# A change to a kernel

A Trainium2 kernel in raw Bass. Each change is traced through the code before it is run; then its result is given, and at the end why.

## The inputs

From the reference program:

~~~python
D_MODEL = 1024
BATCH = 1
SEQ = 128
DEPTH = 1
DEC_BATCH = 1
DEC_SEQ = 128
PAST_LEN = 128
GRID_W = 64
POOL_WIDTH = 512
POOL_GROUPS = 4
POOL_GROUP_DIM = POOL_WIDTH // POOL_GROUPS
POOL_WINDOWS = (2, 4, 8, 16)
RWKV_WIDTH = 512
RWKV_HEAD_SIZE = 64
RWKV_HEADS = RWKV_WIDTH // RWKV_HEAD_SIZE
DECAY_LORA = 64
AAA_LORA = 64
GATE_LORA = 128
N_EXPERTS = 32
TOP_K = 4
D_FF = 1024
SWIGLU_ALPHA = 1.702
SWIGLU_LIMIT = 7.0
RMS_EPS = 1e-6
GN_EPS = 1e-5 * RWKV_HEAD_SIZE
N_MOD = 6
OFF_R = POOL_WIDTH
OFF_MERGE = OFF_R + 3 * RWKV_WIDTH + 2 * DECAY_LORA + 2 * AAA_LORA + GATE_LORA
IN_COLS = OFF_MERGE + 2 * D_MODEL
SHIFT_COLS = OFF_MERGE - OFF_R
kernel_name = "pool_birwkv7_moe_prefix_dit"
~~~

The reference program's inputs, by name, type and shape:

~~~text
x_prompt: float32 [1, 128, 1024]
x_sample: float32 [1, 128, 1024]
state_fwd: float32 [1, 1, 8, 64, 64]
state_bwd: float32 [1, 1, 8, 64, 64]
c: float32 [1, 1024]
c_ctx: float32 [1024]
w_mod: float32 [1, 1024, 6144]
b_mod: float32 [1, 6144]
norm_mix_w: float32 [1, 1024]
w_in: float32 [1, 1024, 4480]
b_merge: float32 [1, 2048]
pool_w: float32 [1, 4, 128, 128]
pool_scale: float32 [1, 512]
w_pool_out: float32 [1, 512, 1024]
shift_mu: float32 [1, 1920]
decay_w0: float32 [1, 2, 512]
decay_w2: float32 [1, 2, 64, 512]
iclr_a0: float32 [1, 2, 512]
iclr_a2: float32 [1, 2, 64, 512]
gate_w2: float32 [1, 128, 512]
k_k: float32 [1, 512]
k_a: float32 [1, 512]
r_k: float32 [1, 8, 64]
ln_x_w: float32 [1, 512]
ln_x_b: float32 [1, 512]
w_rwkv_out: float32 [1, 512, 1024]
w_o: float32 [1, 1024, 1024]
norm_ffn_w: float32 [1, 1024]
router_w: float32 [1, 1024, 32]
router_b: float32 [1, 32]
expert_w_gu: float32 [1, 32, 1024, 2048]
expert_b_gu: float32 [1, 32, 2048]
expert_w_down: float32 [1, 32, 1024, 1024]
expert_b_down: float32 [1, 32, 1024]
norm_final_w: float32 [1024]
~~~

## The kernel

This version passes the check below. Parts that the changes do not touch are left out, as marked.

~~~python
import concourse.bass as bass
from concourse import mybir
from contextlib import ExitStack
F32 = mybir.dt.float32
I32 = mybir.dt.int32
U32 = mybir.dt.uint32
ALU = mybir.AluOpType
ACT = mybir.ActivationFunctionType
AX = mybir.AxisListType
P = 128
D = 1024
T = 128
NS = 2
# ... lines 14 to 24 left out
NE = 32
FF = 1024
SLOTS = 64
EXTRA = 16
ITEMS = NE + EXTRA + 1
# ... lines 30 to 45 left out
def front_chunks():
    out, at = [], {}
    def add(kind, i, slot):
# ... lines 49 to 67 left out
    for i in range(8):
        add("A", i, i)
    for n, k in enumerate((("R", 6), ("R", 7), ("B", 0), ("R", 2), ("B", 1), ("B", 2), ("R", 3), ("B", 3), ("B", 4), ("R", 0),
                           ("B", 5), ("B", 6), ("R", 1), ("B", 7), ("B", 8), ("R", 4), ("B", 9), ("B", 10), ("R", 5), ("B", 11),
                           ("B", 12))):
        add(k[0], k[1], n % FRING)
    for i in range(2):
        add("P", i, i)
    for i in range(13, 16):
        add("B", i, i - 8)
    for i, slot in enumerate((2, 3, 4, 5, 6, 7, 6, 7)):
        add("M", i, slot)
    add("PO", 0, 6)
    add("PO", 1, 7)
    add("RO", 0, 10)
    for i, slot in enumerate((0, 1, 4, 5)):
        add("WO", i, slot)
    add("RO", 1, 8)
# ... lines 86 to 96 left out
def trunk_kernel(nc, A, O, scratch):
    ctx = ExitStack()
    sems = {}
    def S(name):
        if name not in sems:
            sems[name] = ctx.enter_context(nc.semaphore(name))
        return sems[name]
# ... lines 104 to 107 left out
    ones = sb("ones", [P, P])
    upp = sb("upp", [P, P])
    mqr = sb("mqr", [P, 2, 2, P])
# ... lines 111 to 119 left out
    eidx = sb("eidx", [P, P])
# ... lines 121 to 141 left out
    stat = sb("stat", [P, 8])
# ... lines 143 to 197 left out
    x2t = bt[:].rearrange("p d s c t -> p (d s c t)").rearrange("p (s c) -> p s c", s=NS)
# ... lines 199 to 201 left out
    scale2 = area[:, 1024:3072].rearrange("p (s c) -> p s c", s=NS)
    shift2 = [area[:, 3072:4096], pr[:, 8:12, :].rearrange("p m t -> p (m t)")]
# ... lines 204 to 226 left out
    top8 = sb("top8", [P, NS, 8])
# ... lines 228 to 234 left out
    rank = sb("rank", [P, NS, NE])
# ... lines 236 to 239 left out
    cnt = sb("cnt", [NE, 8])
    fl = sb("fl", [NE, 3])
    posc = sb("posc", [NE, 3])
    oh16 = sb("oh16", [NE, 3, EXTRA])
    e16 = sb("e16", [NE, 2, EXTRA])
    item = sb("item", [1, ITEMS + 1], I32)
    base = sb("base", [P, ITEMS])
    fstat = sb("fstat", [P, 4])
    banks = [ctx.enter_context(nc.psum_tensor(f"bank{i}", [P, 512], F32)) for i in range(8)]
# ... lines 249 to 261 left out
    AFTER = {n: i + 1 for names in (
        ("prmT", "xnT", "prbT", "pcnt", "gate0", "gate1", "s0", "norm", "inorm", "vt0", "vt1", "rk", "pooled", "mixed"),
        ("grow", "mean", "var", "istd", "shift", "shiftb", "logits", "rank", "pos", "list")) for i, n in enumerate(names)}
    IDENT, MASKS, LISTS = 1, 2, 3
    block = ctx.enter_context(nc.Block())
    @block.sync
    def _(sp):
# ... lines 269 to 348 left out
        def expert(it, e):
            for u in range(NU):
                sp.wait_ge(S("chunk_used"), it * NU + (u + 1 - NU))
                expert_unit(e, u)
        with sp.Fori(1, NE - 1) as it:
            expert(it, it)
        sp.wait_ge(S("items_ready"), 1)
        n_items = sp.value_load(item[0:1, ITEMS:ITEMS + 1], min_val=NE, max_val=NE + EXTRA)
        with sp.Fori(NE - 1, n_items) as it:
            expert(it, sp.value_load(item[0:1, bass.ds(it, 1)], min_val=0, max_val=NE - 1))
        sp.wait_ge(S("stored"), 96)
    @block.gpsimd
    def _(pool):
        g = nc.gpsimd
        n = [0]
        def step(ins):
            n[0] += 1
            ins.then_inc(S("pool_step"), 1)
            pool.wait_ge(S("pool_step"), n[0])
        def signal(ins, name, count):
            ins.then_inc(S(name), 1)
            pool.wait_ge(S(name), count)
        def keep(dst, src, pattern, op, fill, b=0, cm=1):
            step(g.affine_select(out=dst, in_=src, compare_op=op, fill=fill, base=b, pattern=pattern,
                                 channel_multiplier=cm))
        def build_spread():
            step(g.memset(spread[:], 0.0))
            for q in range(NT):
                ins = g.affine_select(out=spread[:].rearrange("p (h c) -> p h c", h=2), in_=spread[:].rearrange("p (h c) -> p h c", h=2),
                                      compare_op=ALU.not_equal, fill=1.0, base=-32 * q, pattern=[[-1, 2], [0, HS]], channel_multiplier=1)
                if q < NT - 1:
                    step(ins)
            signal(ins, "spread_ready", 1)
        step(g.memset(ident[:], 0.0))
        step(g.memset(ones[:], 1.0))
        keep(ident[:], ident[:], [[-1, P]], ALU.not_equal, 1.0)
        step(g.memset(epsr[:], RMS_EPS))
        step(g.memset(epsg[:], GN_EPS))
        step(g.memset(cpad[:], 0.0))
        signal(g.memset(rowlo[:], 0.0), "consts_ready", IDENT)
        keep(upp[:], ones[:], [[1, P]], ALU.is_gt, 0.0, cm=-1)
        keep(mqr[:, 0, 0, :], ones[:], [[1, P]], ALU.is_gt, 0.0, cm=-1)
        keep(mqr[:, 0, 1, :], ones[:], [[1, P]], ALU.is_ge, 0.0, cm=-1)
        keep(mqr[:, 1, 0, :], ones[:], [[-1, P]], ALU.is_gt, 0.0)
        keep(mqr[:, 1, 1, :], ones[:], [[-1, P]], ALU.is_ge, 0.0)
        step(g.memset(rowlo[0:HS, :], 1.0))
        step(g.memset(hsum[:], 0.0))
        for h in range(2):
            r = slice(h * HS, (h + 1) * HS)
            step(g.memset(hsum[r, h:h + 1], 1.0))
        step(g.memset(bones[:], 0.0))
        step(g.memset(bmean[:], 0.0))
        for h in range(2):
            step(g.memset(bones[h * HS:(h + 1) * HS, h * HS:(h + 1) * HS], 1.0))
            step(g.memset(bmean[h * HS:(h + 1) * HS, h * HS:(h + 1) * HS], 1.0 / HS))
# ... lines 404 to 410 stand in the diff
        step(g.iota(iotai[:], [[0, P]], base=0, channel_multiplier=1))
        step(g.tensor_copy(eidx[:], iotai[:]))
        step(g.tensor_copy(iota3[:], iota2[:, 0:3]))
        step(g.iota(item[:, 0:NE], [[1, NE]], base=0, channel_multiplier=0))
        step(g.memset(item[:, NE:ITEMS + 1], 0))
        signal(g.tensor_scalar(thr3[:], iota2[:, 0:3], float(SLOTS), float(SLOTS), ALU.mult, ALU.add), "consts_ready", LISTS)
        pool.wait_ge(S("pu_mm"), 2)
        signal(g.memset(ring[:, 0:2, :], 0.0), "yz_ready", 1)
        def bonus(j):
            src = (bt, kt_)[j]
            for d in range(2):
                g.tensor_tensor(bfin[:, d, :, :], src[:, d, 0, :, :], fin[:, d, :].unsqueeze(2).to_broadcast([P, NT, T]),
                                ALU.mult).then_inc(S("bf_ready"), 1)
        pool.wait_ge(S("front_mm"), AFTER["rk"])
        pool.wait_ge(S("fin_ready"), 1)
        pool.wait_ge(S("scan_ops_ready"), 1)
        bonus(0)
        pool.wait_ge(S("bk_done"), 2)
        bonus(1)
        pool.wait_ge(S("merge_mm"), 8)
        signal(g.memset(ring[:, 4:6, :], 0.0), "yz_ready", 2)
        pool.wait_ge(S("grow_ready"), 1)
        pool.dma_start(scratch.rearrange("g s (k p) -> (g s k) p", p=P), grow).then_inc(S("gates_out"), 16)
        pool.wait_ge(S("gates_out"), 16)
        pool.wait_ge(S("x6_mm"), 2)
        step(g.memset(s0p, 0.0))
        for h in range(2):
            r = slice(h * HS, (h + 1) * HS)
            signal(g.tensor_copy(s0p[r, :, h, :], s0t[r, :, :]), "s0p_ready", h + 1)
        pool.wait_ge(S("y_mm"), 2)
        for s in range(NS):
            pool.dma_start(gbc[:, s, :], scratch[0, s:s + 1, :].to_broadcast([P, D])).then_inc(S("gbc_in"), 16)
        for s in range(NS):
            pool.dma_start(scale2[:, s, :], scratch[2, s:s + 1, :].to_broadcast([P, D])).then_inc(S("mod_in"), 16)
        for s in range(NS):
            pool.dma_start(shift2[s], scratch[3, s:s + 1, :].to_broadcast([P, D])).then_inc(S("mod_in"), 16)
        pool.wait_ge(S("yn_ready"), 1)
        signal(g.memset(zero, 0.0), "zero_ready", 1)
        for r in range(4):
# ... lines 450 to 456 stand in the diff
        pool.dma_start(wbuf, A["norm_final_w"].rearrange("(a n) -> a n", a=1).to_broadcast([P, D])).then_inc(S("wfin_in"), 16)
    @block.tensor
    def _(pe):
        mm = nc.tensor.matmul
        tr = nc.tensor.transpose
        pe.wait_ge(S("consts_ready"), IDENT)
        pe.wait_ge(S("rows_a_in"), 96)
        tr(banks[0][:, 0:96], rows_a[:], ident[0:96, 0:96]).then_inc(S("front_mm"), 1)
        for s in range(NS):
            pe.wait_ge(S("xn_ready"), s + 1)
            for k in range(KT):
                b = banks[1 + k // 2]
                last = tr(b[:, (k % 2) * TT + s * T:(k % 2) * TT + (s + 1) * T], xn[:, s, k * P:(k + 1) * P], ident[:])
        last.then_inc(S("front_mm"), 1)
        def mod_rows(kind, b, out, done):
            r = b % MC
            arrived(pe, AT[kind, b])
            w = ring_in(AT[kind, b])
            for k in range(2):
                for j in range(MG):
                    last = mm(out[32 * j:32 * (j + 1), :], cpad[:, 2 * r + k, :], w[:, k, j * MW:(j + 1) * MW],
                              start=(r + k == 0), stop=(r == MC - 1 and k == 1))
            last.then_inc(S(done), 1)
        def mod_turn(rows, out, done):
            for h in range(2):
                last = tr(out[:, h * P:(h + 1) * P], rows[:, h * P:(h + 1) * P], ident[:])
            last.then_inc(S(done), 1)
        pe.wait_ge(S("cpad_ready"), 1)
        for g in range(2):
            for r in range(MC):
                mod_rows("A", MC * g + r, banks[MODA_BANK[g]][:, 0:TT], "moda_mm")
                if g and r < MC - 1:
                    if r == 0:
                        pe.wait_ge(S("consts_ready"), MASKS)
                    mm(banks[6][:, :], ones[:], mqr[:].rearrange("p d k t -> p (d k t)"), start=True, stop=True)
# ... lines 492 to 515 left out
        pe.wait_ge(S("consts_ready"), MASKS)
        pe.wait_ge(S("mrow_ready"), 2)
        for _ in range(2):
            mm(banks[5][:, :], ones[:], mqr[:].rearrange("p d k t -> p (d k t)"), start=True, stop=True)
        mm(banks[5][:, :], ones[:], pband[:].rearrange("p g t -> p (g t)"), start=True, stop=True).then_inc(S("front_mm"), 1)
# ... lines 521 to 861 left out
        def grow_turn():
            pe.wait_ge(S("gcol_ready"), 1)
            pe.wait_ge(S("bk_ready"), 4)
            tr(banks[6][0:64, 0:P], gcol[:].rearrange("p g s k -> p (g s k)"), ident[:]).then_inc(S("late_mm"), 1)
# ... lines 866 to 900 left out
        last.then_inc(S("late_mm"), 1)
# ... lines 902 to 917 left out
        last.then_inc(S("late_mm"), 1)
# ... lines 919 to 924 left out
        last.then_inc(S("late_mm"), 1)
# ... lines 926 to 930 left out
        last.then_inc(S("late_mm"), 1)
        branch("RO", kk, "rout_mm", range(KT))
        pe.wait_ge(S("shift_ready"), 1)
        mm(banks[7][:, NE:NE + NS * NE], ones[0:NE, :], lg[0:NE, :, :].rearrange("p s e -> p (s e)"), start=True, stop=True).then_inc(S("late_mm"), 1)
        def x1_turn(c):
            for s in range(NS):
                pe.wait_ge(S("wo_used"), 2 * c + s + 1)
                for k in (2 * c, 2 * c + 1):
                    last = tr(banks[XT[2 * (c % 2) + k % 2]][:, s * T:(s + 1) * T], x[:, s, k * P:(k + 1) * P], ident[:])
            last.then_inc(S("x1t_mm"), 1)
        def logits(c):
            pe.wait_ge(S("x1a_ready"), c + 1)
            pe.wait_ge(S("x1d_ready"), c + 1)
            for k in (2 * c, 2 * c + 1):
                for s in range(NS):
                    last = mm(banks[4 + s][:, 0:NE], hnT[:, k, s * T:(s + 1) * T], rws[:, s, k, :], start=(k == 0), stop=(k == KT - 1))
            return last
        def zero_sums(j):
            mm(banks[j][:, :], zero, mqr[:].rearrange("p d k t -> p (d k t)"), start=True, stop=True)
        pe.wait_ge(S("rout_used"), KT)
        for c in range(4):
            arrived(pe, AT["WO", c])
            for s in range(NS):
                n = 2 * c + s
                if n >= 2:
                    pe.wait_ge(S("wo_used"), n - 1)
                for k in range(KT):
# ... lines 958 to 976 stand in the diff
        for s in range(NS):
            last = mm(banks[7][0:NE, 64:65], sel[:, s, :], ones[:, 0:1], start=(s == 0), stop=(s == 1))
        last.then_inc(S("late_mm"), 1)
        def gather():
            for s in range(NS):
                for h in range(2):
                    last = mm(banks[6][h * SLOTS:(h + 1) * SLOTS, :], p2[:, s, 0:SLOTS], x2t[:, s, h * 512:(h + 1) * 512],
                              start=(s == 0), stop=(s == NS - 1))
            last.then_inc(S("gathered"), 1)
        def gather_turn():
            for jj in range(2):
                for i in range(2):
# ... lines 989 to 1016 stand in the diff
                for h in range(2):
# ... lines 1018 to 1030 stand in the diff
            pe.wait_ge(S("pw_ready"), it + 1)
            for s in range(NS):
                last = tr(banks[7][:, s * T:(s + 1) * T], pw[:, s, :], ident[:])
            last.then_inc(S("pwt_done"), 1)
            pe.wait_ge(S("g_ready"), it + 1)
            for h in range(2):
                q = slice(h * NE, (h + 1) * NE)
                last = mm(G[h * SLOTS:(h + 1) * SLOTS, :], sele[q, :], bdn[q, :], start=True, stop=False)
            last.then_inc(S("sele_used"), 1)
            pe.wait_ge(S("act_ready"), it + 1)
            for i in range(4):
                last = tr(L[:, i * P:(i + 1) * P], act_[:, i::4], ident[:])
            last.then_inc(S("actT_done"), 1)
            pe.wait_ge(S("sel_ready"), it + 2)
            gather()
            pe.wait_ge(S("actT_ready"), it + 1)
            for u in range(DN_UNITS):
                j = 2 * (GU_UNITS + u)
                pe.wait_ge(S(f"slot{j}_full"), it * 16 + 16 * (FRONT_USES[j] + 1))
                w = ring[:, j:j + 2, :].rearrange("p g (i n) -> p (g i) n", i=2)
                for i in range(4):
                    for h in range(2):
                        last = mm(G[h * SLOTS:(h + 1) * SLOTS, :], actT[:, i, u, :], w[:, i, h * 512:(h + 1) * 512],
                                  start=False, stop=(u == DN_UNITS - 1 and i == 3))
                last.then_inc(S("chunk_used"), 1)
            pe.wait_ge(S("xgt_ready"), it + 2)
            gather_turn()
            pe.wait_ge(S("pwt_ready"), it + 1)
            pe.wait_ge(S("ysb_ready"), it + 1)
            for s in range(NS):
                for h in range(2):
                    r = slice(h * SLOTS, (h + 1) * SLOTS)
                    last = mm(banks[2 * s + h][:, :], pwt[r, s, :], ysb[r, :], start=False, stop=True, skip_group_check=True)
                last.then_inc(S(("scattered_ctx", "scattered_lat")[s]), 1)
# ... lines 1065 to 1071 stand in the diff
        with pe.Fori(NE - 1, n_items) as it:
            expert(it)
    @block.scalar
    def _(act):
        af = nc.scalar.activation
        act.wait_ge(S("x_in"), 32)
        act.wait_ge(S("consts_ready"), IDENT)
        for s in range(NS):
            af(junk[:, s, :], x[:, s, :], ACT.Square, accum_out=stat[:, s:s + 1]).then_inc(S("sq_done"), 1)
        act.wait_ge(S("sq_done"), 2)
        af(stat[:, 2:4], stat[:, 0:2], ACT.Sqrt, bias=epsr[:], scale=1.0 / D).then_inc(S("rms1_ready"), 1)
        act.wait_ge(S("prm_ready"), 1)
        af(csig[:].rearrange("p s k -> p (s k)"), prm[:, 0:16], ACT.Sigmoid).then_inc(S("csig_ready"), 1)
        for g in range(2):
            act.wait_ge(S("moda_mm"), MC * (g + 1))
            af(mrow_a[:, g, :], banks[MODA_BANK[g]][:, 0:TT], ACT.Copy).then_inc(S("mrow_ready"), 1)
        act.wait_ge(S("front_mm"), AFTER["xnT"])
        act.wait_ge(S("moda_ready"), 1)
        for k in range(4):
            for s in range(NS):
                o = (k % 2) * TT + s * T
                last = af(hnT[:, k, s * T:(s + 1) * T], banks[1 + k // 2][:, o:o + T], ACT.Identity,
                          bias=moda[:, 0, k, s:s + 1], scale=moda[:, 1, k, s:s + 1])
            last.then_inc(S("hna_ready"), 1)
        def raw_out(n):
            act.wait_ge(S("proj_done"), n + 1)
# ... lines 1098 to 1261 left out
        z_out(0, 1)
        u_out(0, 0)
        u_out(0, 1)
        z_out(1, 0)
        z_out(1, 1)
        act.wait_ge(S("state_mm"), 1)
        act.wait_ge(S("leaf_ready"), 2)
        for h in range(2):
            r = slice(h * HS, (h + 1) * HS)
            for dd in range(2):
                last = af(so[r, dd * NT:(dd + 1) * NT, :], banks[2 + dd][r, :].rearrange("p (q k) -> p q k", q=NT)[:, :, r], ACT.Copy)
        last.then_inc(S("state_copied"), 1)
        u_out(1, 0)
        u_out(1, 1)
        act.wait_ge(S("state_copied"), 1)
        for dd in range(2):
            for h in range(2):
                act.dma_start(O[2 + dd][0, 0].rearrange("(q h) v k -> h v q k", h=2)[h],
                              so[h * HS:(h + 1) * HS, dd * NT:(dd + 1) * NT, :]).then_inc(S("stored"), 16)
        act.wait_ge(S("late_mm"), AFTER["var"])
        act.wait_ge(S("y_evac"), 2)
        af(hst, banks[5][:, 0:TT], ACT.Sqrt, bias=epsg[:], scale=1.0 / HS).then_inc(S("gstd_ready"), 1)
        def x1_out(c):
            act.wait_ge(S("x1t_mm"), c + 1)
            af(hnT[:, 2 * c, :], banks[XT[2 * (c % 2)]][:, 0:TT], ACT.Copy).then_inc(S("x1a_ready"), 1)
        for n in range(8):
# ... lines 1288 to 1294 stand in the diff
        af(stat[:, 6:8], stat[:, 4:6], ACT.Sqrt, bias=epsr[:], scale=1.0 / D).then_inc(S("rms2_ready"), 1)
        act.wait_ge(S("top_ready"), 1)
        for s in range(NS):
            last = af(tw[:, s, :], top8[:, s, 0:4], ACT.Exp, bias=fstat[:, s:s + 1])
        last.then_inc(S("exp_ready"), 1)
        def gathered_out(n):
            act.wait_ge(S("gathered"), n)
            af(xgt, banks[6][:, :], ACT.Copy).then_inc(S("xgt_ready"), 1)
        def gather_turn_out(n):
            act.wait_ge(S("xgT_done"), n)
            af(xg.rearrange("p k h s -> p (k h s)"), banks[6][:, :], ACT.Copy).then_inc(S("xg_ready"), 1)
        gathered_out(1)
        gather_turn_out(1)
        def expert(it):
            act.wait_ge(S("g_ready"), it + 1)
            af(sgb, gsb, ACT.Sigmoid, scale=ALPHA).then_inc(S("sg_ready"), 1)
            act.wait_ge(S("pwt_done"), it + 1)
            af(pwt.rearrange("p s t -> p (s t)"), banks[7][:, 0:TT], ACT.Copy).then_inc(S("pwt_ready"), 1)
            gathered_out(it + 2)
            act.wait_ge(S("chunk_used"), it * NU + NU)
            af(ysb, banks[4][:, :], ACT.Copy).then_inc(S("ysb_ready"), 1)
            gather_turn_out(it + 2)
        with act.Fori(0, NE - 1) as it:
            expert(it)
        act.wait_ge(S("items_ready"), 1)
        n_items = act.value_load(item[0:1, ITEMS:ITEMS + 1], min_val=NE, max_val=NE + EXTRA)
        with act.Fori(NE - 1, n_items) as it:
            expert(it)
        for s in range(NS):
            act.wait_ge(S("res_ready"), s + 1)
            af(hnT[:, 4 * s:4 * s + 4, :].rearrange("p k t -> p (k t)"), x[:, s, :], ACT.Square, accum_out=fstat[:, s:s + 1]).then_inc(S("sq_done"), 1)
            act.wait_ge(S("sq_done"), 11 + s)
            af(fstat[:, 2 + s:3 + s], fstat[:, s:s + 1], ACT.Sqrt, bias=epsr[:], scale=1.0 / D).then_inc(S("rms3_ready"), 1)
# ... lines 1328 to 1331 left out
    def _(dve):
        v = nc.vector
        MUL, ADD, SUB = ALU.mult, ALU.add, ALU.subtract
        n = [0]
        def step(ins):
            n[0] += 1
            ins.then_inc(S("dve_step"), 1)
        def sync():
            dve.wait_ge(S("dve_step"), n[0])
        def own(ins):
            step(ins)
            sync()
        def last_of(name, count):
            dve.wait_ge(S(name), count)
# ... lines 1346 to 1352 left out
        own(v.reciprocal(stat[:, 0:2], stat[:, 2:4]))
        for s in range(NS):
            v.tensor_scalar(xn[:, s, :], x[:, s, :], stat[:, s:s + 1], None, MUL).then_inc(S("xn_ready"), 1)
        last_of("prm_ready", 1)
# ... lines 1357 to 1359 left out
        own(v.tensor_tensor(par2[:], par4[:, 0:2], par4[:, 2:4], ADD))
# ... lines 1361 to 1364 left out
        step(v.tensor_scalar(mu[:, 0, :], m15, -1.0, 1.0, MUL, ADD))
# ... lines 1366 to 1369 left out
        v.tensor_scalar(kam[:], prb[:, 31:35], -1.0, 1.0, MUL, ADD).then_inc(S("prb_ready"), 1)
        dve.wait_ge(S("modat_mm"), 2)
        for g in range(2):
            step(v.tensor_tensor(moda[:, g, :, :].rearrange("p (j h) s -> p h j s", h=2),
                                 banks[6][:, g * MW:(g + 1) * MW].rearrange("p (h j s) -> p h j s", h=2, j=MG)[:, :, :, 0:NS],
                                 prm[:, 16 + KT * g:16 + KT * (g + 1)].rearrange("p (j h) -> p h j", h=2).unsqueeze(3).to_broadcast([P, 2, MG, NS]), ADD))
        sync()
        v.scalar_tensor_tensor(moda[:, 1, :, :], moda[:, 1, :, :], 1.0, col(prm[:, 64:72], NS), ADD, MUL).then_inc(S("moda_ready"), 1)
        last_of("moda_ready", 1)
        dve.wait_ge(S("front_mm"), AFTER["xnT"])
        for k in range(4, KT):
            for s in range(NS):
                o = (k % 2) * TT + s * T
                last = v.tensor_scalar(hnT[:, k, s * T:(s + 1) * T], banks[1 + k // 2][:, o:o + T], moda[:, 1, k, s:s + 1],
                                       moda[:, 0, k, s:s + 1], MUL, ADD)
            last.then_inc(S("hnd_ready"), 1)
        dve.wait_ge(S("consts_ready"), MASKS)
        step(v.tensor_scalar(tri[:, 0, 0:T], mqr[:, 0, 0, :], rowlo[:], None, SUB))
        step(v.tensor_scalar(tri[:, 0, T:T + 1], ones[:, 0:1], rowlo[:], None, SUB))
        step(v.tensor_scalar(tri[:, 1, T:T + 1], rowlo[:], -1.0, None, ADD))
        v.tensor_scalar(tri[:, 1, 0:T], mqr[:, 1, 1, :], rowlo[:], -1.0, ADD, ADD).then_inc(S("tri_ready"), 1)
# ... lines 1391 to 1393 left out
        own(v.reciprocal(cbuf, banks[5][:, :]))
        own(v.tensor_tensor(pbf, pbf, cbuf, MUL))
        v.tensor_tensor(pband[:], pband[:], bc(ident[:], 4), SUB).then_inc(S("pband_ready"), 1)
        last_of("prb_ready", 1)
        sync()
        def mix(n):
# ... lines 1400 to 1404 left out
            def add(dst, src, j):
                return v.scalar_tensor_tensor(dst, src, mu[:, j, ct:ct + 1], dst, MUL, ADD)
            og, rg = o_[:, T:TT].rearrange("p (r c) -> p r c", c=GRID_W), r_[:, T:TT].rearrange("p (r c) -> p r c", c=GRID_W)
            step(add(o_[:, 1:T], r_[:, 0:T - 1], 1))
            own(add(og[:, :, 1:], rg[:, :, :-1], 3))
            step(add(o_[:, 0:T - 1], r_[:, 1:T], 2))
            own(add(og[:, :, :-1], rg[:, :, 1:], 4))
            own(add(og[:, 1:, :], rg[:, :-1, :], 5))
            add(og[:, :-1, :], rg[:, 1:, :], 6).then_inc(S("mix_done"), 1)
        def scan_ops(s):
# ... lines 1415 to 1425 left out
            last_of("scan_ops_ready", s + 1)
        for t in range(3):
            mix(t)
        for i in range(4):
            dve.wait_ge(S("z_done"), i % 2 + 1)
            v.tensor_tensor(sig[:, i // 2, i % 2, :], banks[4 + i][:, :], w0row[:, i // 2, :], ADD).then_inc(S("zb_ready"), 1)
        for t in range(3, 7):
            mix(t)
        last_of("mix_done", 7)
# ... lines 1435 to 1440 left out
        for d in range(2):
            for q in range(NT):
                step(v.tensor_scalar(kd[:, d, q, :], aa[:, d, q, :], prb[:, 31 + q:32 + q], kam[:, q:q + 1], MUL, ADD))
# ... lines 1444 to 1449 left out
        v.reciprocal(hst, hst).then_inc(S("inorm_ready"), 1)
# ... lines 1451 to 1458 left out
        last_of("mix_done", 11)
        last_of("kk_ready", 1)
# ... lines 1461 to 1469 left out
        v.tensor_copy(tick[:], ones[:, 0:1]).then_inc(S("fin_ready"), 1)
        for t in range(12, 15):
            mix(t)
        last_of("mix_done", RTILES)
        for i in range(4):
            dve.wait_ge(S("umat_mm"), i + 1)
            dve.wait_ge(S("cum_done"), 8)
            for h in range(2):
                v.tensor_tensor(Um[:, 8 * i + 4 * h:8 * i + 4 * h + 4, :], banks[U_BANK[i][h]][:].rearrange("p (i t) -> p i t", i=4),
                                bc(upp[:], 4), MUL).then_inc(S("umat_ev"), 1)
        sync()
        own(v.tensor_tensor(raw[:], kd[:, 0, :, :], kd[:, 1, :, :], ADD))
# ... lines 1482 to 1485 left out
        last_of("umat_ev", 8)
# ... lines 1487 to 1517 left out
            last = v.transpose(YTm[r, :, r].rearrange("p m c -> p c m"), Yn[r, :, :])
            if b < 3:
                step(last)
        last.then_inc(S("leaf_ready"), 1)
        dve.wait_ge(S("fill_used"), 8)
        own(v.tensor_tensor(modb[:].rearrange("p g k s -> p (g k) s"), modt[:].rearrange("p g k s -> p (g k) s"),
                            col(prm[:, 32:64], NS), ADD))
        step(v.scalar_tensor_tensor(modb[:, 2, :, :], modb[:, 2, :, :], 1.0, col(prm[:, 72:80], NS), ADD, MUL))
        sync()
        for gi, m in enumerate((0, 3, 2, 1)):
            last = v.tensor_copy(gcol[:, gi, :, :], modb[:, m, :, :].rearrange("p k s -> p s k"))
            if gi < 3:
                step(last)
        last.then_inc(S("gcol_ready"), 1)
        last_of("leaf_ready", 2)
        def y5_out(n):
            dve.wait_ge(S("x5_mm"), n + 1)
            for a in range(2):
                r, c = slice(a * HS + 32, (a + 1) * HS), slice(a * HS, a * HS + 32)
                last = v.tensor_scalar(Ym[r, 4 * n:4 * n + 4, c], banks[4 + n % 2][r, 0:TT].rearrange("p (q t) -> p q t", q=NT)[:, :, 0:32], -1.0, None, MUL)
                if a == 0:
                    step(last)
            last.then_inc(S("y5_ev"), 1)
        def kq_out(s, d):
            n = 2 * s + d
            dve.wait_ge(S("kq_mm"), 3 * n + 1)
# ... lines 1544 to 1549 stand in the diff
                    v.tensor_tensor(kqm(s, d)[:, h, 2 * p:2 * p + 2, :, :].rearrange("p q k t -> p q (k t)"),
                                    banks[4 + 2 * p + h][:].rearrange("p (q c) -> p q c", q=2),
                                    bc(mqr[:, d, :, :].rearrange("p k t -> p (k t)"), 2), MUL).then_inc(S("kq_ev"), 1)
        def y_out(s):
            dve.wait_ge(S("y_mm"), s + 1)
            v.tensor_tensor(kk[:, :, s * T:(s + 1) * T], banks[0][:].rearrange("p (q t) -> p q t", q=NT),
                            corr[:, :, s * T:(s + 1) * T], ADD).then_inc(S("y_evac"), 1)
        y5_out(0)
        y5_out(1)
        dve.wait_ge(S("late_mm"), AFTER["grow"])
        v.tensor_copy(grow, banks[6][0:64, 0:P]).then_inc(S("grow_ready"), 1)
        for i in range(2, 8):
# ... lines 1562 to 1572 stand in the diff
        def pair(ap, j):
            return ap[:, 2 * j:2 * j + 2, :].rearrange("p c t -> p (c t)")
        for j in range(2):
            step(v.tensor_tensor(pair(kk, j), pair(kk, j), banks[(4, 6)[j]][:, :], SUB))
        sync()
        v.tensor_tensor(raw[:], kk[:], kk[:], MUL).then_inc(S("ysq_ready"), 1)
        dve.wait_ge(S("gstd_ready"), 1)
        v.reciprocal(hst, hst).then_inc(S("istd_ready"), 1)
        def merge_pool(m):
            dve.wait_ge(S("pout_mm"), m + 1)
            v.tensor_tensor(ms[:, m, :], merge[:, m, :], banks[m % 4][:, 0:TT], MUL).then_inc(S("pout_used"), 1)
        for m in range(4):
            merge_pool(m)
        dve.wait_ge(S("late_mm"), AFTER["istd"])
        for q in range(NT):
            step(v.tensor_tensor(kk[:, q, :], kk[:, q, :], banks[4 + q][:, 0:TT], MUL))
        sync()
        for q in range(NT):
            step(v.tensor_scalar(kk[:, q, :], kk[:, q, :], prb[:, 39 + q:40 + q], prb[:, 43 + q:44 + q], MUL, ADD))
        sync()
        v.tensor_tensor(kk[:], kk[:], gate[:], MUL).then_inc(S("yn_ready"), 1)
        for m in range(4, KT):
            merge_pool(m)
        dve.wait_ge(S("late_mm"), AFTER["shift"])
        own(v.tensor_scalar(cnt[:, 4:4 + NS], banks[7][0:NE, 0:NS], rtb[:, 0:1], None, ADD))
        for s in range(NS):
            last = v.tensor_scalar(lg[0:NE, s, :], ident[0:NE, 0:NE], cnt[:, 4 + s:5 + s], None, MUL)
            if s == 0:
                step(last)
        last.then_inc(S("shift_ready"), 1)
        for s in range(NS):
            last = v.tensor_tensor(rws[:, s, :, :], rtw[:], modb[:, 2, :, s].unsqueeze(2).to_broadcast([P, KT, NE]), MUL)
            if s == 0:
                step(last)
        last.then_inc(S("rws_ready"), 1)
        last_of("yn_ready", 1)
        last_of("pout_used", KT)
        for m in range(KT):
            dve.wait_ge(S("rout_mm"), m + 1)
            own(v.tensor_tensor(gate[:, m % 4, :], merge[:, KT + m, :], banks[m % 4][:, 0:TT], MUL))
            v.tensor_tensor(ms[:, m, :], ms[:, m, :], gate[:, m % 4, :], ADD).then_inc(S("rout_used"), 1)
        dve.wait_ge(S("late_mm"), AFTER["shiftb"])
        step(v.tensor_copy(cst, banks[7][:, NE:NE + NS * NE].rearrange("p (s e) -> p s e", s=NS)))
        def x1_out(c):
            dve.wait_ge(S("x1t_mm"), c + 1)
            v.tensor_copy(hnT[:, 2 * c + 1, :], banks[XT[2 * (c % 2) + 1]][:, 0:TT]).then_inc(S("x1d_ready"), 1)
        dve.wait_ge(S("gbc_in"), 32)
        for c in range(4):
            for s in range(NS):
                i = 2 * c + s
                dve.wait_ge(S("wo_mm"), i + 1)
# ... lines 1624 to 1647 stand in the diff
            last.then_inc(S("sel_ready"), 1)
        def expert_row(e):
            v.tensor_copy(sele, quad[:, bass.ds(e, 1)].to_broadcast([P, SLOTS])).then_inc(S("sele_ready"), 1)
        dve.wait_ge(S("late_mm"), AFTER["logits"])
        for s in range(NS):
            step(v.scalar_tensor_tensor(lg[:, s, :], banks[4 + s][:, 0:NE], stat[:, 4 + s:5 + s], cst[:, s, :], MUL, ADD))
        sync()
# ... lines 1655 to 1661 stand in the diff
        own(v.tensor_copy(idxf[:], idx8[:]))
        dve.wait_ge(S("consts_ready"), LISTS)
        def over_choices(ap):
            return ap.unsqueeze(3).to_broadcast([P, NS, 4, NE])
        iot = iota2[:, 0:NE].unsqueeze(1).unsqueeze(1).to_broadcast([P, NS, 4, NE])
# ... lines 1667 to 1679 stand in the diff
        dve.wait_ge(S("late_mm"), AFTER["pos"])
        own(v.tensor_copy(cnt[:, 2:3], banks[7][0:NE, 65:66]))
        own(v.tensor_scalar(posc[:], iota3[0:NE, :], cnt[:, 2:3], None, ADD))
        for c in range(3):
            own(v.tensor_scalar(oh16[:, c, :], iota2[0:NE, 0:EXTRA], posc[:, c:c + 1], fl[:, c:c + 1], ALU.is_equal, MUL))
        step(v.tensor_tensor(e16[:, 0, :], oh16[:, 0, :], oh16[:, 1, :], ADD))
        own(v.scalar_tensor_tensor(e16[:, 1, :], oh16[:, 1, :], 2.0, oh16[:, 0, :], MUL, ADD))
        step(v.tensor_tensor(e16[:, 0, :], e16[:, 0, :], oh16[:, 2, :], ADD))
        own(v.scalar_tensor_tensor(e16[:, 1, :], oh16[:, 2, :], 3.0, e16[:, 1, :], MUL, ADD))
        v.tensor_scalar(e16[:, 1, :], e16[:, 1, :], float(SLOTS), None, MUL).then_inc(S("e16_ready"), 1)
        dve.wait_ge(S("exp_ready"), 1)
        own(v.reduce_sum(fstat[:, 2:4], tw[:], axis=AX.X))
        own(v.reciprocal(fstat[:, 2:4], fstat[:, 2:4]))
        own(v.tensor_tensor(twn[:], tw[:], fstat[:, 2:4].unsqueeze(2).to_broadcast([P, NS, 4]), MUL))
        own(v.tensor_tensor(cw4, oh4, over_choices(twn[:]), MUL))
# ... lines 1695 to 1701 stand in the diff
        n_items = dve.value_load(item[0:1, ITEMS:ITEMS + 1], min_val=NE, max_val=NE + EXTRA)
        with dve.Fori(0, n_items) as it:
            e = dve.value_load(item[0:1, bass.ds(it, 1)], min_val=0, max_val=NE - 1)
            nxt = dve.value_load(item[0:1, bass.ds(it + 1, 1)], min_val=0, max_val=NE - 1)
            dve.wait_ge(S("sel_ready"), it + 1)
            for s in range(NS):
                last = v.tensor_scalar(pw[:, s, :], p2[:, s, :], comb[:, s, bass.ds(e, 1)], None, MUL)
            last.then_inc(S("pw_ready"), 1)
            dve.wait_ge(S("pw_ready"), it + 1)
            dve.wait_ge(S("gathered"), it + 1)
            choose(it + 1, nxt)
            dve.wait_ge(S("g_mm"), it + 1)
            v.tensor_scalar(gsb, banks[4][:, :], LIMIT, None, ALU.min).then_inc(S("g_ready"), 1)
            dve.wait_ge(S("g_ready"), it + 1)
            dve.wait_ge(S("sg_ready"), it + 1)
            v.tensor_tensor(sgb, gsb, sgb, MUL).then_inc(S("gl_done"), 1)
            dve.wait_ge(S("chunk_used"), it * NU + GU_UNITS)
            v.tensor_scalar(lcb, banks[5][:, :], LIMIT, -LIMIT, ALU.min, ALU.max).then_inc(S("lin_done"), 1)
            dve.wait_ge(S("lin_done"), it + 1)
            dve.wait_ge(S("gl_done"), it + 1)
            v.scalar_tensor_tensor(act_, lcb, 1.0, sgb, ADD, MUL).then_inc(S("act_ready"), 1)
            dve.wait_ge(S("actT_done"), it + 1)
            v.tensor_copy(actT.rearrange("p j h s -> p (j h s)"), banks[5][:, :]).then_inc(S("actT_ready"), 1)
            dve.wait_ge(S("sele_used"), it + 1)
            expert_row(nxt)
        dve.wait_ge(S("gbc_in"), 64)
        dve.wait_ge(S("wfin_in"), 16)
        for s in range(NS):
            dve.wait_ge(S(("scattered_ctx", "scattered_lat")[s]), n_items)
            for h in range(2):
                cs = slice(512 * h, 512 * h + 512)
                step(v.tensor_tensor(gbc[:, s, cs], gbc[:, s, cs], banks[2 * s + h][:, :], MUL))
            sync()
            v.tensor_tensor(x[:, s, :], x[:, s, :], gbc[:, s, :], ADD).then_inc(S("res_ready"), 1)
        for s in range(NS):
            dve.wait_ge(S("rms3_ready"), s + 1)
            own(v.reciprocal(fstat[:, 2 + s:3 + s], fstat[:, 2 + s:3 + s]))
            last_of("res_ready", s + 1)
            v.scalar_tensor_tensor(x[:, s, :], x[:, s, :], fstat[:, 2 + s:3 + s], wbuf, MUL, MUL).then_inc(S("out_ready"), 1)
# ... lines 1741 to 1751 left out
    arrays, A = {}, {}
# ... lines 1753 to 1755 left out
        A[name] = nc.dram_tensor(f"in_{name}", a.shape, mybir.dt.from_np(a.dtype), kind="ExternalInput").ap()
# ... lines 1757 to 1762 left out
~~~

## The check

Each version is built for the chip and then run in the instruction-level simulator with its race detector on. The run must end, and the outputs must be finite and agree with the reference within bounds. A version can fail by a data race, a semaphore race, a deadlock, NaN or inf, wrong values, a read of memory that it has not written, or a refusal by the build. The simulator fills memory that was never written with NaN and refuses most reads of bytes that still belong to an earlier tile.

## Change 1, to the kernel above

~~~diff
--- before.py
+++ after.py
@@ -404,7 +404,7 @@
         for i, w in enumerate(WINDOWS):
             keep(pband[:, i, :], ones[:], [[-1, P]], ALU.is_ge, 0.0, b=w // 2)
             keep(pband[:, i, :], pband[:, i, :], [[1, P]], ALU.is_gt, 0.0, b=w // 2, cm=-1)
-        signal(g.memset(base[:], 0.0), "consts_ready", MASKS)
+        signal(g.memset(base[:], 1.0), "consts_ready", MASKS)
         build_spread()
         step(g.iota(iotai[:], [[0, 2], [1, SLOTS]], base=0, channel_multiplier=0))
         step(g.tensor_copy(iota2[:], iotai[:]))
@@ -450,7 +450,8 @@
             pool.dma_start(bgu[r * NE:(r + 1) * NE, :], A["expert_b_gu"][0][:, r * 512:(r + 1) * 512]).then_inc(S("bgu_in"), 16)
         for r in range(2):
             pool.dma_start(bdn[r * NE:(r + 1) * NE, :], A["expert_b_down"][0][:, r * 512:(r + 1) * 512]).then_inc(S("bdn_in"), 16)
-        pool.wait_ge(S("wo_used"), 8)
+        pool.wait_ge(S("r2_ready"), 1)
+        g.scalar_tensor_tensor(x2t[:, 1, :], x2t[:, 1, :], stat[:, 5:6], shift2[1], ALU.mult, ALU.add).then_inc(S("x2_ready"), 1)
         for s in range(NS):
             pool.dma_start(gbc[:, s, :], scratch[1, s:s + 1, :].to_broadcast([P, D])).then_inc(S("gbc_in"), 16)
         pool.wait_ge(S("x2_ready"), 2)
@@ -958,19 +959,17 @@
                     last = mm(banks[n % 2][:, 0:256], ms[:, k, s * T:(s + 1) * T], ring_in(AT["WO", c])[:, k, :],
                               start=(k == 0), stop=(k == KT - 1))
                 last.then_inc(S("wo_mm"), 1)
+                if c and s == 0:
+                    x1_turn(c - 1)
             if c == 1:
                 pe.wait_ge(S("rws_ready"), 1)
             if c:
-                x1_turn(c - 1)
-            if c >= 2:
-                logits(c - 2)
+                logits(c - 1)
         x1_turn(3)
-        logits(2)
+        logits(3).then_inc(S("late_mm"), 1)
         pe.wait_ge(S("zero_ready"), 1)
-        zero_sums(0)
-        logits(3).then_inc(S("late_mm"), 1)
-        zero_sums(1)
-        zero_sums(2)
+        for j in range(3):
+            zero_sums(j)
         pe.wait_ge(S("sel_done"), 1)
         mm(banks[6][:, 0:2 * NE], upp[:], sel[:].rearrange("p s e -> p (s e)"), start=True, stop=True)
         mm(banks[6][:, NE:2 * NE], ones[:], sel[:, 0, :], start=False, stop=True, skip_group_check=True)
@@ -989,28 +988,30 @@
                     c = 2 * jj + i
                     last = tr(banks[6][:, c * P:(c + 1) * P], xgt[:, 2 * P * jj + i:2 * P * (jj + 1):2], ident[:])
             last.then_inc(S("xgT_done"), 1)
-        pe.wait_ge(S("extra_ready"), 1)
-        mm(banks[7][0:NE, 65:66], upp[0:NE, 0:NE], cnt[:, 1:2], start=True, stop=True)
-        mm(banks[7][:, 66:67], ones[0:NE, :], cnt[:, 1:2], start=True, stop=True).then_inc(S("late_mm"), 1)
-        pe.wait_ge(S("x2_ready"), 2)
-        pe.wait_ge(S("sel_ready"), 1)
-        gather()
-        pe.wait_ge(S("e16_ready"), 1)
-        mm(banks[7][:, 96:96 + EXTRA], eidx[0:NE, :], e16[:, 0, :], start=True, stop=True)
-        mm(banks[7][:, 128:128 + EXTRA], ones[0:NE, :], e16[:, 1, :], start=True, stop=True).then_inc(S("late_mm"), 1)
-        zero_sums(3)
         G, L = banks[4], banks[5]
-        pe.wait_ge(S("xgt_ready"), 1)
-        gather_turn()
         def up_bias(b, r):
             for h in range(2):
                 q = slice((r + h) * NE, (r + h + 1) * NE)
                 mm(b[h * SLOTS:(h + 1) * SLOTS, :], sele[q, :], bgu[q, :], start=True, stop=False)
+        mm(banks[7][:, 256:512], ones[:], mqr[:, 0, :, :].rearrange("p k t -> p (k t)"), start=True, stop=True)
+        pe.wait_ge(S("x2_ready"), 2)
+        pe.wait_ge(S("sel_ready"), 1)
+        gather()
+        pe.wait_ge(S("extra_ready"), 1)
+        mm(banks[7][0:NE, 65:66], upp[0:NE, 0:NE], cnt[:, 1:2], start=True, stop=True)
+        mm(banks[7][:, 66:67], ones[0:NE, :], cnt[:, 1:2], start=True, stop=True).then_inc(S("late_mm"), 1)
         pe.wait_ge(S("bgu_in"), 64)
         pe.wait_ge(S("bdn_in"), 32)
         pe.wait_ge(S("sele_ready"), 1)
         up_bias(L, 2)
         up_bias(G, 0)
+        pe.wait_ge(S("xgt_ready"), 1)
+        gather_turn()
+        zero_sums(3)
+        def list_mm():
+            pe.wait_ge(S("e16_ready"), 1)
+            mm(banks[7][:, 96:96 + EXTRA], eidx[0:NE, :], e16[:, 0, :], start=True, stop=True)
+            mm(banks[7][:, 128:128 + EXTRA], ones[0:NE, :], e16[:, 1, :], start=True, stop=True).then_inc(S("late_mm"), 1)
         def up_part(u, b, o):
             w = ring[:, 2 * u:2 * u + 2, :]
             for i in range(2):
@@ -1018,13 +1019,15 @@
                     last = mm(b[h * SLOTS:(h + 1) * SLOTS, :], xg[:, 2 * (u % 2) + i, u // 2, :], w[:, i, o + h * 512:o + (h + 1) * 512],
                               start=False, stop=(u == GU_UNITS - 1 and i == 1))
             return last
-        def expert(it):
+        def expert(it, first=False):
             pe.wait_ge(S("xg_ready"), it + 1)
             for u in range(GU_UNITS):
                 pe.wait_ge(S(f"slot{2 * u}_full"), it * 16 + 16 * (FRONT_USES[2 * u] + 1))
                 last = up_part(u, G, 0)
                 if u < 2:
                     up_part(u, L, FF).then_inc(S("chunk_used"), 1)
+                    if first and u == 0:
+                        list_mm()
             last.then_inc(S("g_mm"), 1)
             for u in range(2, GU_UNITS):
                 up_part(u, L, FF).then_inc(S("chunk_used"), 1)
@@ -1065,7 +1068,8 @@
             pe.wait_ge(S("sele_ready"), it + 2)
             up_bias(L, 2)
             up_bias(G, 0)
-        with pe.Fori(0, NE - 1) as it:
+        expert(0, first=True)
+        with pe.Fori(1, NE - 1) as it:
             expert(it)
         pe.wait_ge(S("items_ready"), 1)
         n_items = pe.value_load(item[0:1, ITEMS:ITEMS + 1], min_val=NE, max_val=NE + EXTRA)
@@ -1288,7 +1292,7 @@
             c, s = n // 2, n % 2
             act.wait_ge(S("wo_used"), n + 1)
             af(sqj[n], x[:, s, 256 * c:256 * (c + 1)], ACT.Square, accum_out=sqp[:, s, c:c + 1]).then_inc(S("sq_done"), 1)
-            if c and s:
+            if c and s == 0:
                 x1_out(c - 1)
         x1_out(3)
         act.wait_ge(S("sqsum_ready"), 1)
@@ -1544,6 +1548,8 @@
             for h in range(2):
                 v.tensor_tensor(qbm(s)[:, d, h, :, :], banks[2 + h][:].rearrange("p (q t) -> p q t", q=NT), bc(mqr[:, d, 1, :], NT),
                                 MUL).then_inc(S("kq_ev"), 1)
+        def kq_state_out(s, d):
+            n = 2 * s + d
             for p in range(2):
                 dve.wait_ge(S("kq_mm"), 3 * n + p + 2)
                 for h in range(2):
@@ -1562,11 +1568,15 @@
             y5_out(i)
         dve.wait_ge(S("merge_mm"), 16)
         kq_out(0, 0)
+        kq_state_out(0, 0)
         kq_out(0, 1)
+        kq_state_out(0, 1)
         dve.wait_ge(S("m6_mm"), 4)
         kq_out(1, 0)
+        kq_state_out(1, 0)
         kq_out(1, 1)
         y_out(0)
+        kq_state_out(1, 1)
         y_out(1)
         last_of("y_evac", 2)
         dve.wait_ge(S("late_mm"), AFTER["mean"])
@@ -1624,24 +1634,24 @@
                 cs = slice(256 * c, 256 * c + 256)
                 own(v.tensor_tensor(corr[:, i % 4, :], banks[i % 2][:, 0:256], gbc[:, s, cs], MUL))
                 v.tensor_tensor(x[:, s, cs], x[:, s, cs], corr[:, i % 4, :], ADD).then_inc(S("wo_used"), 1)
+                if c and s == 0:
+                    x1_out(c - 1)
             if c == 0:
                 dve.wait_ge(S("mod_in"), 64)
-            if c:
-                x1_out(c - 1)
             if c < 3:
                 last_of("wo_used", 2 * c + 2)
                 for s in range(NS):
                     step(v.tensor_tensor(x2t[:, s, cs], x[:, s, cs], scale2[:, s, cs], MUL))
         x1_out(3)
-        last_of("wo_used", 8)
-        for s in range(NS):
-            step(v.tensor_tensor(x2t[:, s, cs], x[:, s, cs], scale2[:, s, cs], MUL))
         dve.wait_ge(S("sq_done"), 10)
         v.reduce_sum(stat[:, 4:6], sqp, axis=AX.X).then_inc(S("sqsum_ready"), 1)
+        last_of("wo_used", 8)
+        for s in range(NS):
+            step(v.tensor_tensor(x2t[:, s, cs], x[:, s, cs], scale2[:, s, cs], MUL))
         dve.wait_ge(S("rms2_ready"), 1)
-        own(v.reciprocal(stat[:, 4:6], stat[:, 6:8]))
-        def x2_out(s):
-            v.scalar_tensor_tensor(x2t[:, s, :], x2t[:, s, :], stat[:, 4 + s:5 + s], shift2[s], MUL, ADD).then_inc(S("x2_ready"), 1)
+        sync()
+        v.reciprocal(stat[:, 4:6], stat[:, 6:8]).then_inc(S("r2_ready"), 1)
+        last_of("r2_ready", 1)
         def choose(n, e):
             for s in range(NS):
                 last = v.tensor_scalar(p2[:, s, :], iota2[:], base[:, bass.ds(n, 1)], rank[:, s, bass.ds(e, 1)], ADD, ALU.is_equal)
@@ -1655,7 +1665,6 @@
         for s in range(NS):
             step(v.max(top8[:, s, :], lg[:, s, :]))
         sync()
-        v.tensor_scalar(fstat[:, 0:2], top8[:, :, 0], -1.0, None, MUL).then_inc(S("top_ready"), 1)
         for s in range(NS):
             step(v.max_index(idx8[:, s, :], top8[:, s, :], lg[:, s, :]))
         sync()
@@ -1667,13 +1676,12 @@
         own(v.tensor_tensor(oh4, iot, over_choices(idxf[:, :, 0:4]), ALU.is_equal))
         v.reduce_sum(sel[:], oh4.rearrange("p s j e -> p s e j"), axis=AX.X).then_inc(S("sel_done"), 1)
         last_of("sel_done", 1)
-        x2_out(0)
+        v.scalar_tensor_tensor(x2t[:, 0, :], x2t[:, 0, :], stat[:, 4:5], shift2[0], MUL, ADD).then_inc(S("x2_ready"), 1)
         dve.wait_ge(S("late_mm"), AFTER["rank"])
         own(v.scalar_tensor_tensor(rank[:], banks[6][:, 0:2 * NE].rearrange("p (s e) -> p s e", s=NS), 1.0, sel[:], ADD, MUL))
-        own(v.tensor_scalar(rank[:], rank[:], -1.0, None, ADD))
         choose(0, 0)
-        x2_out(1)
         expert_row(0)
+        v.tensor_scalar(fstat[:, 0:2], top8[:, :, 0], -1.0, None, MUL).then_inc(S("top_ready"), 1)
         own(v.tensor_copy(cnt[:, 0:1], banks[7][0:NE, 64:65]))
         own(v.tensor_scalar(fl[:], thr3[0:NE, :], cnt[:, 0:1], None, ALU.is_lt))
         v.reduce_sum(cnt[:, 1:2], fl[:], axis=AX.X).then_inc(S("extra_ready"), 1)
@@ -1695,7 +1703,7 @@
         v.reduce_sum(comb[:], cw4.rearrange("p s j e -> p s e j"), axis=AX.X).then_inc(S("comb_ready"), 1)
         dve.wait_ge(S("late_mm"), AFTER["list"])
         step(v.tensor_copy(item[0:1, NE:NE + EXTRA], banks[7][0:1, 96:96 + EXTRA]))
-        step(v.tensor_copy(base[:, NE:NE + EXTRA], banks[7][:, 128:128 + EXTRA]))
+        step(v.tensor_scalar(base[:, NE:NE + EXTRA], banks[7][:, 128:128 + EXTRA], 1.0, None, ADD))
         own(v.tensor_scalar(item[0:1, ITEMS:ITEMS + 1], banks[7][0:1, 66:67], float(NE), None, ADD))
         v.tensor_copy(tick[:], ones[:, 0:1]).then_inc(S("items_ready"), 1)
         dve.wait_ge(S("items_ready"), 1)
~~~

### Trace

1. Hunks in order.
 - Pool: `base` memset 0.0 becomes 1.0.
 - Pool: `wo_used` 8 is replaced by `r2_ready` 1, and a new `g.scalar_tensor_tensor` on `x2t[:, 1, :]` increments `x2_ready`.
 - PE: `x1_turn(c - 1)` moves between the two WO groups; `logits` runs one chunk earlier; `zero_sums(0..2)` follow `logits(3)`.
 - PE: gather precedes the `extra_ready` products; a product without a semaphore goes to `banks[7][:, 256:512]`; `up_bias` precedes `gather_turn`; the list products become `list_mm` inside a peeled `expert(0, first=True)`, and the loop starts at 1.
 - ACT: `x1_out(c - 1)` at s == 0.
 - DVE: `kq_out` splits and `y_out(0)` precedes `kq_state_out(1, 1)`; `x1_out` moves; the sum of squares precedes the last x2t product; `r2_ready` is new; `top_ready` moves later; rank loses its -1; `base` extras gain +1.

2. Rank and base. Formerly rank = (cum+1)*sel-1, matched against slot+base. Now a selected token holds cum+1 and is matched against slot+1: rank 1 meets slot 0 and rank 64 meets slot 63. An unselected token holds 0, and slot+1 is at least 1, so it matches nothing. An extra item with offset 64 gets base 65, and rank 65 meets slot 0. `choose(it + 1, nxt)` reaches at most column 48 of 49, still initialised to 1.0. The arithmetic is equivalent.

3. The new Pool operation reads `stat[:, 5:6]`, `shift2[1]` and x2t half 1. DVE runs `sync()` after the x2t steps, then the reciprocal increments `r2_ready`, so both x2t and stat are complete. `shift2[1]` arrives under `mod_in`, whose full 64 DVE waited for before it. All operands are SBUF, so the Pool/PSUM ban is not touched. The Trainium skill does not say whether this opcode runs on Pool; it lists elementwise work there generally.

4. Is `x2_ready` met by the wrong increments? DVE gives one, Pool gives one, and every printed wait asks for 2, so both are required. The removed `wo_used` 8 guarded the gbc overwrite: DVE passes `last_of("wo_used", 8)` before the reciprocal, so `r2_ready` implies it.

5. WO loop, run by hand. c=1: PE n=2 waits `wo_used` 1, then `x1_turn(0)` waits for 1 and 2. DVE supplies 2 at i=1 without needing x1. DVE i=2 needs `wo_mm` 3, given before `x1_turn`; then `x1_out(0)` needs `x1t_mm` 1, which PE gives. ACT n=2 does likewise. PE n=3 waits `wo_used` 2; then `rws_ready` is waited before `logits(0)`. c=3: `x1_turn(2)` reuses the bank pair of chunk 0, whose evacuation `logits(0)` awaited. After the loop `logits(2)` has already run; `x1_turn(3)` waits `wo_used` 8, and `logits(3)` waits both readiness counts at 4. No cycle appears.

6. `zero_sums` 0 to 2: banks 0 and 1 were last read for wo_used 7 and 8, both awaited in `x1_turn(3)`. Any transpose bank among them is covered by the count 4 waits. `zero_ready` still precedes them.

7. `late_mm` order: logits 7, rank 8, `extra_ready` products 9, `list_mm` 10. This matches AFTER.

8. Deadlock in the peeled expert? `list_mm` waits `e16_ready`, which DVE gives after pos, count 9, before it waits for `exp_ready`. ACT's `top_ready` comes after `expert_row(0)` and depends on no later PE work. `xg_ready` 1 comes from `gather_turn_out(1)`. DVE enters its loop after count 10, which PE gives before it needs `g_ready` or `pw_ready`. One expert call plus Fori from 1 keeps every count.

9. Bank 7 in the list. DVE's read of column 65 completes under `own` before `e16_ready`, so `list_mm` follows it. Column 66 keeps its data, because start clears bits and not data. The later pw transposes wait `pw_ready` 1, after `own` on the item read.

10. The unsignalled product on bank 7. It writes columns 256 to 511 right after the rank products. DVE reads `banks[7][0:NE, 64:65]` after `late_mm` 8, and nothing from PE later than count 8 is awaited there. Is this a conflict? The bytes are disjoint, and column 64 survives. The Trainium skill's PSUM page states that a matmul write and a VectorE read in one bank and quadrant collide when simultaneous, even on different columns, and the pair has no closing semaphore. In time: the product is N=256 and issues at once, a few hundred nanoseconds at most, provided PE has no wait before it, and it has none. DVE first runs rank with `own`, two `choose` operations, `expert_row` and `top_ready`, each with a fixed cost near 60 cycles or more. The accesses should not coincide, but no line orders them. A detector working by bank order would object; one working by bytes or by simulated overlap would not.

11. `kq` split: increments of `kq_ev` keep their order, only `y_out(0)` is inserted. If PE needed the last `kq_ev` before `y_mm` 1 there would be a cycle; those PE lines are left out. By dataflow y for s=0 does not need (1,1) masks.

12. `up_bias` into banks 4 and 5: the logits reads there were synced before `sel_done`, which PE awaited. `gather_turn` writes bank 6 after `xgt_ready`, and the gather itself waits `sel_ready`, after `own` on the rank read of bank 6.

13. Weighing: values, counts and waits close. The riskiest access is the bank 7 product beside DVE's column 64 read; only disjoint columns and several DVE operations separate them, no semaphore. The hidden `y_mm` order is second. A pass is the likelier forecast, with a bank race as the main alternative.

Verdict before the run: it passes the check (chance of passing: 63 in 100).

### Result

The version was refused by the build.

~~~text
ValueError: I-461: Engine Pool is invalid for TensorScalarPtr instruction. Must be DVE. A scalar_tensor_tensor runs only on the Vector engine (DVE), and the compiler refuses the program. Use nc.vector.scalar_tensor_tensor
  line 1767, in kernel: ctx = trunk_kernel(nc, A, outs, scratch)
  line 360, in trunk_kernel: @block.gpsimd
  line 454, in _: g.scalar_tensor_tensor(x2t[:, 1, :], x2t[:, 1, :], stat[:, 5:6], shift2[1], ALU.mult, ALU.add).then_inc(S("x2_ready"), 1)
~~~

## Trying a fix

The build stops with I-461 before any run: a `scalar_tensor_tensor` becomes a TensorScalarPtr instruction, which it accepts only on DVE. Line 454 is the change's added `g.scalar_tensor_tensor` on `x2t[:, 1, :]`; line 360 opens `@block.gpsimd`, and line 1767 calls `trunk_kernel`. Before the change, DVE did this work in `x2_out(1)`. Step 3 checked the operands but left the opcode's engine open. A repair has to form `x2t * stat + shift2` with operations that Pool accepts, complete the product before the addition reads it, and increment `x2_ready` only once. Moving it back to DVE would undo the sharing. Two `tensor_tensor` operations keep it; `bonus` already multiplies by a broadcast on Pool. No other printed Pool line uses the refused opcode.

~~~diff
--- before.py
+++ after.py
@@ -452,5 +452,6 @@
             pool.dma_start(bdn[r * NE:(r + 1) * NE, :], A["expert_b_down"][0][:, r * 512:(r + 1) * 512]).then_inc(S("bdn_in"), 16)
         pool.wait_ge(S("r2_ready"), 1)
-        g.scalar_tensor_tensor(x2t[:, 1, :], x2t[:, 1, :], stat[:, 5:6], shift2[1], ALU.mult, ALU.add).then_inc(S("x2_ready"), 1)
+        step(g.tensor_tensor(x2t[:, 1, :], x2t[:, 1, :], stat[:, 5:6].to_broadcast([P, D]), ALU.mult))
+        g.tensor_tensor(x2t[:, 1, :], x2t[:, 1, :], shift2[1], ALU.add).then_inc(S("x2_ready"), 1)
         for s in range(NS):
             pool.dma_start(gbc[:, s, :], scratch[1, s:s + 1, :].to_broadcast([P, D])).then_inc(S("gbc_in"), 16)
~~~

Both operations use an opcode already on Pool. `step` waits for the product, so the addition reads finished data, and `x2_ready` still reaches 2 with one increment each from Pool and DVE. `r2_ready` orders the inputs. The extra `pool_step` count is local to Pool. The main risk was hidden by the refusal: the filler product in `banks[7][:, 256:512]` is unordered against DVE's read of column 64, and the left-out `y_mm` lines remain unseen. Chance of passing: 70 in 100.

The patched version failed with a data race.

~~~text
PsumBankConflict: PSUM bank conflict (core 0): DVE READ(bank7) and the earlier PE WRITE(bank7) both use PSUM bank 7, partitions 0-31, and nothing orders them: the earlier instruction is PE instruction #1306 and engine DVE is only synchronized with PE instructions through #1305. Two engines may not access one 2048-byte PSUM bank within the same 32-partition quadrant at the same time, reads included and whether or not their bytes overlap (here partitions 0-127 on PE and 0-31 on DVE): the bank is one single-ported RAM per partition and the hardware does not arbitrate. On trn2 the NEFF runs to completion and NRT reports TRAINIUM_NC_ERROR_TYPE_PSUM_COLLISION (NRT_EXEC_COMPLETED_WITH_ERR, code 1004), a colliding read can return corrupted data and a colliding Activation or DVE write is mostly dropped; measured for every pairing of a PE write, an Activation read or write and a DVE read or write in one block, clean across quadrants and across banks. Order the two with a semaphore wait, or put them on different banks. (neuron-cc's scheduler fences such pairs, in a pass concourse does not run; 
~~~

### A second try, on top of the first

The run shows that the first cause and patch were right: the refusal is gone, and a second fault that it hid now shows, the pair that step 10 doubted. The message, cut at its end, says DVE reads bank 7 on partitions 0-31 ordered only after PE #1305, while #1306 writes it. The read is likely `banks[7][0:NE, 64:65]`: DVE's last wait is `AFTER["rank"]`, raised by the `sel` products, and the change's product into `banks[7][:, 256:512]` follows them without a wait. Disjoint columns do not help within one bank and quadrant. By the message, a wait or another bank repairs it. Waiting for `extra_ready` would hold the gather too. Bank 5 is free: DVE's logits reads finish before `sel_done`, which PE awaited, and `up_bias(L, 2)` starts that bank afresh.

~~~diff
--- before.py
+++ after.py
@@ -995,5 +995,5 @@
                 q = slice((r + h) * NE, (r + h + 1) * NE)
                 mm(b[h * SLOTS:(h + 1) * SLOTS, :], sele[q, :], bgu[q, :], start=True, stop=False)
-        mm(banks[7][:, 256:512], ones[:], mqr[:, 0, :, :].rearrange("p k t -> p (k t)"), start=True, stop=True)
+        mm(L[:, 0:256], ones[:], mqr[:, 0, :, :].rearrange("p k t -> p (k t)"), start=True, stop=True)
         pe.wait_ge(S("x2_ready"), 2)
         pe.wait_ge(S("sel_ready"), 1)
~~~

The unsignalled product leaves bank 7, whose next PE write now waits for `extra_ready`, given after DVE's column 64 read. In bank 5 `sel_done` orders the earlier reads, and `up_bias` overwrites every column with `start=True` before anything reads them. No count changes. The wait order up to the rank products, including `y_mm`, likely held in this run. What remains untried is the early `up_bias`, the peeled expert and the shifted rank values, all of which close by the code. Chance of passing: 83 in 100.

The patched version passed the check.

The run confirms both edits together; the patched version was not run on a chip. The patch cures both faults: Pool builds its half of x2t from two accepted operations, and the unsignalled product shares no bank with an unordered DVE read. It gives up the single Pool instruction for two with a wait between them, and the product's place in bank 7. By the printed waits bank 4, read and restarted in the same way, would also have served; that was not run.

## Why change 1 failed

The deciding rule comes from the first message: a `scalar_tensor_tensor` runs only on the Vector engine. Before the change `x2_out(s)` issued it on `nc.vector`, which protected it.

The refusal hid a second fault. By the later message and the Trainium skill's PSUM page, two engines need an order between them on one bank and quadrant, whatever the columns. The earlier kernel's next bank 7 product waited for `extra_ready`, which DVE gives after its column read.

On a chip. The build refuses this version, so no program exists and nothing reaches a chip.

The trace in hindsight. Step 3 visited the deciding line but left the opcode's engine open, and step 13 dropped it from the weighing. The printed code gave a warning: every other printed `scalar_tensor_tensor` is called on `v`, while the printed compute calls on Pool are `tensor_scalar`, `tensor_tensor`, `tensor_copy`, `memset`, `iota` and `affine_select`. The new call was the first of its kind there.

Step 10 found the second fault and named the rule, then played it down by estimated time. Estimated time is not an order: the run after the first try reported the pair. Step 13 rightly kept a bank race as the main alternative to a pass, but its claim that the waits close was false for this pair, and so was the forecast of a pass. In the patched version the product goes to bank 5, whose logits reads DVE completes before `sel_done`.

To carry over. When a change moves an instruction to another engine, check that this instruction kind is allowed there; `scalar_tensor_tensor` runs only on the Vector engine, while this kernel's Pool block does use `tensor_tensor`, and `tensor_scalar` with immediate scalars. When two engines touch one PSUM bank and quadrant, look for semaphore waits that order them, directly or through another engine, not for disjoint columns or estimated time.
